# A change to a kernel

A Trainium2 kernel in raw Bass. Each change is traced through the code before it is run; then its result is given, and at the end why.

## The inputs

From the reference program:

~~~python
D_MODEL = 1024
BATCH = 1
SEQ = 512
DEPTH = 1
HEAD_DIM = 64
A_HEADS = 4
IDX_HEADS = 8
IDX_DIM = 32
DSA_TOPK_MAX = 256
B_HEADS = 4
B_KV_HEADS = 2
WINDOW = 128
C_HEADS = 4
MOBA_BLOCK = 256
MOBA_TOPK = 3
MOBA_Q_CHUNK = 64
D_HEADS = 4
Q_BLOCK = 128
N_BRANCH = 4
BRANCH_WIDTH = 4 * HEAD_DIM
PEER_HEADS = 8
N_KEYS = 128
N_EXPERTS = N_KEYS * N_KEYS
PEER_QDIM = 128
PEER_TOPK = 16
PEER_CHUNK = 128
LN_EPS = 1e-5
NEG_INF = -1e30
DEEPNORM_ALPHA = (2 * DEPTH) ** 0.25
DEEPNORM_BETA = (8 * DEPTH) ** -0.25
IN_WIDTHS = (
    A_HEADS * HEAD_DIM, HEAD_DIM, HEAD_DIM,
    IDX_HEADS * IDX_DIM, IDX_DIM, IDX_HEADS,
    B_HEADS * HEAD_DIM, B_KV_HEADS * HEAD_DIM, B_KV_HEADS * HEAD_DIM,
    C_HEADS * HEAD_DIM, C_HEADS * HEAD_DIM, C_HEADS * HEAD_DIM,
    D_HEADS * HEAD_DIM, D_HEADS * HEAD_DIM, D_HEADS * HEAD_DIM,
    N_BRANCH * D_MODEL,
)
IN_COLS = sum(IN_WIDTHS)
V_COLUMN_GROUPS = (2, 8, 11, 14)
kernel_name = 'hybrid_dsa_swa_moba_stickbreak_peer'
def setup_inputs(seed: int = 0) -> dict:
    key = jax.random.key(seed)
    ks = jax.random.split(key, 13)
    nrm = lambda k, shape: jax.random.normal(k, shape, jnp.float32)
    x = nrm(ks[0], (BATCH, SEQ, D_MODEL))
    bounds = np.concatenate([[0], np.cumsum(IN_WIDTHS)])
    col_scale = np.ones((IN_COLS,), np.float32)
    for gi in V_COLUMN_GROUPS:
        col_scale[bounds[gi]:bounds[gi + 1]] = DEEPNORM_BETA
    w_in = nrm(ks[1], (DEPTH, D_MODEL, IN_COLS)) * (D_MODEL ** -0.5) * jnp.asarray(col_scale)
    w_branch = nrm(ks[2], (DEPTH, N_BRANCH, BRANCH_WIDTH, D_MODEL)) * (BRANCH_WIDTH ** -0.5 * DEEPNORM_BETA)
    w_out = nrm(ks[3], (DEPTH, D_MODEL, D_MODEL)) * (D_MODEL ** -0.5 * DEEPNORM_BETA)
    attn_sinks = 0.5 * nrm(ks[4], (DEPTH, B_HEADS))
    ln1_g = 1.0 + 0.02 * nrm(ks[5], (DEPTH, D_MODEL))
    ln1_b = 0.02 * nrm(ks[6], (DEPTH, D_MODEL))
    peer_wq = nrm(ks[7], (DEPTH, D_MODEL, PEER_HEADS * PEER_QDIM)) * (D_MODEL ** -0.5)
    peer_subkeys = nrm(ks[8], (DEPTH, PEER_HEADS, 2, N_KEYS, PEER_QDIM // 2)) * ((PEER_QDIM // 2) ** -0.5)
    peer_u = nrm(ks[9], (DEPTH, N_EXPERTS, D_MODEL)) * (D_MODEL ** -0.5 * DEEPNORM_BETA)
    peer_v = nrm(ks[10], (DEPTH, N_EXPERTS, D_MODEL)) * ((PEER_HEADS * PEER_TOPK) ** -0.5 * DEEPNORM_BETA)
    ln2_g = 1.0 + 0.02 * nrm(ks[11], (DEPTH, D_MODEL))
    ln2_b = 0.02 * nrm(ks[12], (DEPTH, D_MODEL))
    return {'x': x, 'w_in': w_in, 'w_branch': w_branch, 'w_out': w_out, 'attn_sinks': attn_sinks,
            'ln1_g': ln1_g, 'ln1_b': ln1_b, 'peer_wq': peer_wq, 'peer_subkeys': peer_subkeys,
            'peer_u': peer_u, 'peer_v': peer_v, 'ln2_g': ln2_g, 'ln2_b': ln2_b}
def setup_inputs(seed=0):
    import zlib
    import numpy as np
    out = dict(_drawn_inputs(seed))
    spreads = {}
    factors = {'attn_sinks': 8.0,
     'ln1_g': 2.697,
     'ln1_b': 2.731,
     'peer_wq': 4.89,
     'peer_subkeys': 4.872,
     'peer_u': 5.183,
     'peer_v': 4.875,
     'ln2_g': 2.827,
     'ln2_b': 2.887}
    for name, (base, spread) in spreads.items():
        noise = np.random.default_rng([zlib.crc32(name.encode()), seed]).standard_normal(out[name].shape)
        drawn = base * np.exp(spread * noise) if base else spread * noise
        out[name] = jnp.asarray(drawn.astype(out[name].dtype))
    for name, factor in factors.items():
        out[name] = (out[name] * factor).astype(out[name].dtype)
    return out
~~~

## The kernel

This version passes the check below. Parts that the changes do not touch are left out, as marked.

~~~python
import concourse.bass as bass
from concourse import mybir
F32 = mybir.dt.float32
F32R = mybir.dt.float32r
U32 = mybir.dt.uint32
ALU = mybir.AluOpType
ACT = mybir.ActivationFunctionType
P = 128
S = 512
NT = S // P
DM = 1024
KC = DM // P
HD = 64
SCALE = HD ** -0.5
NH = 4
IH, ID = 8, 32
IDX_SCALE = (IH * ID) ** -0.5
TOPK = 128
EH, EK = 8, 16
NK = 128
ALPHA = 2.0 ** 0.25
EPS = 1e-5
BIG = 1.0e30
UNSEEN = -2.0e38
TAKEN = -3.0e38
SLOPES = [2.0 ** (-8.0 * i / 12) for i in range(1, 13)]
N_IDX = 3
N_FIRST = N_IDX + 6
N_FILL = 29
N_ATT = N_FIRST + N_FILL
N_MERGE = 24
U_OUT = N_ATT + N_MERGE
U_WQ = U_OUT + KC
U_EXP = U_WQ + KC
U_VAL = U_EXP + P
U_END = U_VAL + P
RAW = 4
HI_AHEAD = 3
LO_AHEAD = 2
TOK = 32
BANK_EXP = N_ATT + 16
DT = S - P
NB = DT // TOK
N_QUAD = DT // 4
FIRST_UNITS, ROUTE_UNITS, MARK_UNITS = 16, 12, 16
TAIL = FIRST_UNITS + 3 * (ROUTE_UNITS + MARK_UNITS)
MARK_DOTS = 12
U_SLOTS, V_SLOTS = 4, 6
V_GELU = 19
def routed_at(j):
    return FIRST_UNITS + (j - 1) * (ROUTE_UNITS + MARK_UNITS)
def lo_plan():
    plan, pool, dve = {}, 0, 0
    for n in range(U_EXP + LO_AHEAD, U_END):
        k = n - LO_AHEAD - U_EXP
        if k < FIRST_UNITS or (k < TAIL and (k - FIRST_UNITS) % (ROUTE_UNITS + MARK_UNITS) < ROUTE_UNITS):
            pool += 1
            plan[n] = ("pool", pool)
        else:
            dve += 1
            plan[n] = ("dve", dve)
    return plan
HEADS = [("C", h) for h in range(NH)] + [("D", h) for h in range(NH)] + \
        [("B", h) for h in range(NH)] + [("A", h) for h in range(NH)]
Y_SLOT = {"A": 0, "B": 2, "C": 4, "D": 6}
SET = {"C": 0, "B": 0, "D": 6, "A": 6}
SLOPE = {"A": SLOPES[0::3], "B": SLOPES[1::3], "C": SLOPES[2::3]}
V_CHUNK = {"A": 0, "C": 1, "D": 3, "B": 5}
UNITS = [("proj", s) for s in (6, 7, 9)] + [("proj", s) for s in range(6)] + \
# ... lines 70 to 73 left out
V_UNITS = {2: (9, 0), 7: (4, 1), 8: (5, 2), 13: (10, 3), 14: (11, 4), 20: (4, 5)}
QK_DONE = {"C": 7, "D": 13, "B": 20, "A": 27}
MERGE = []
# ... lines 77 to 81 left out
Y_SPLIT = {(12, 1): (0, 1), (13, 0): (2,), (13, 1): (3,), (14, 0): (4,), (14, 1): (5,), (15, 0): (6,)}
def keys_of(kind, t):
    return (max(t - 1, 0) * P, (1 if t == 0 else 2) * P) if kind == "B" else (0, (t + 1) * P)
def row_at(kind, t):
    return 2 * P * t if kind == "B" else P * t * (t + 1) // 2
def col_at(kt):
    return S * kt - P * kt * (kt - 1) // 2
# ... lines 89 to 100 left out
        by = "dve" if what[0] == "u" and HEADS[what[1]][0] == "D" else "act"
# ... lines 102 to 105 left out
def peer_block(nc, xT, x_rows, w_units, u_units, v_rows, u_rows, sinks, ln1_g, ln1_b, subk, ln2_g, ln2_b,
# ... lines 107 to 110 left out
    def at(name, kb, shape, dt=F32):
        return nc.alloc_sbuf_tensor_at(name, shape, dt, offset=base + int(kb * 1024))
# ... lines 113 to 117 left out
    R = 80
# ... lines 119 to 135 left out
    iota = at("iota", R + 124, [P, P])
# ... lines 137 to 168 left out
    c_col = at("c_col", R + 11.5, [P, EH * EK], U32)
    pick = at("pick", R + 12, [P, 3, P])
    i_T = at("i_T", R + 13.5, [P, 2, P])
    g_hi = at("g_hi", R + 14.5, [P, P], F32R)
    g_lo = at("g_lo", R + 15, [P, P], F32R)
    g_sum = at("g_sum", R + 15.5, [P, 2, EH])
    left = at("left", R + 16, [P, 2, 4, P], F32R)
    right = at("right", R + 20, [P, 2, 4, 2, P], F32R)
    gelu_t = at("gelu_t", R + 32, [P, 2, DT])
    stage = [at(f"stage{i}", R + 84 + 16 * i, [P, P, TOK]) for i in range(2)]
    eid = at("eid", R + 121.5, [P, P], U32)
    g_own = at("g_own", R + 122, [P, P])
    h_own = at("h_own", R + 122.5, [P, P])
    w_own = at("w_own", R + 123, [P, P])
    u_got = [at(f"u_got{i}", R + kb, [P, DM]) for i, kb in enumerate((28, 116, 36, 40))]
    v_got = [at(f"v_got{i}", R + 84 + 4 * i, [P, DM]) for i in range(V_SLOTS)]
    own = [at(f"own{i}", R + 108 + 4 * i, [P, DM]) for i in range(2)]
    gate_in = [at(f"gate_in{i}", R + 0 + 6 * i, [P, NB, 4, TOK]) for i in range(2)]
    gelu_in = [at(f"gelu_in{i}", R + 16 + 6 * i, [P, 4, DT]) for i in range(2)]
    gh_hi = at("gh_hi", R + 44, [P, 4, DT], F32R)
    gh_lo = at("gh_lo", R + 50, [P, 4, DT], F32R)
    gh = at("gh", R + 56, [P, 2, DT])
    ln2_gt = at("ln2_gt", R + 60, [P, DM])
    ln2_bt = at("ln2_bt", R + 64, [P, DM])
    ps = nc.alloc_psum_tensor("ps", [P, 8, S], F32)
    def sem(name):
        return nc.alloc_semaphore(name)
# ... lines 196 to 199 left out
    hi_done, lo_done, unit_done, bank_read = (sem(n) for n in ("hi_done", "lo_done", "unit_done", "bank_read"))
# ... lines 201 to 218 left out
    gelu_out = [sem(f"gelu_out{i}") for i in range(2)]
    route_step, gexp_in, gexp_done, pick_set, pickT_full, pickT_set = (sem(n) for n in (
        "route_step", "gexp_in", "gexp_done", "pick_set", "pickT_full", "pickT_set"))
    mark_set, gate_full, gate_read = sem("mark_set"), sem("gate_full"), sem("gate_read")
    stage_out = [sem(f"stage_out{i}") for i in range(2)]
    eid_set, dot_done, own_gelu, fma_done = (sem(n) for n in ("eid_set", "dot_done", "own_gelu", "fma_done"))
    u_in = [sem(f"u_in{i}") for i in range(U_SLOTS)]
    v_in = [sem(f"v_in{i}") for i in range(V_SLOTS)]
    gate_back = [sem(f"gate_back{i}") for i in range(2)]
    gelu_back = [sem(f"gelu_back{i}") for i in range(2)]
    gh_set, gh_hi_set, gh_lo_set, var2_set, std2_set, out_set = (sem(n) for n in (
        "gh_set", "gh_hi_set", "gh_lo_set", "var2_set", "std2_set", "out_set"))
    def wait_lo(engine, n):
        if n < U_EXP + LO_AHEAD:
            engine.wait_ge(lo_done, n + 1)
        else:
            by, count = lo_by[n]
            engine.wait_ge(lo_pool if by == "pool" else lo_dve, count)
    def pair_slot(p):
        return Y_SLOT[HEADS[2 * p][0]] + p % 2
    def branch_bank(c, n):
        return ps[:, (2 + n if c >= NH else (7, 6, 4, 5)[n] if c % 2 else (2, 3, 0, 1)[n]), :]
    def score_bank(s):
        return ps[:, 2 + s % 2, :]
    def softmax_index(u):
        return u if u < 4 else u - 4
    def keys_scored(u, i):
        return 3 - i if HEADS[u][0] == "D" else i
    with nc.Block() as block:
        @block.sync
        def _(sp):
            def load_unit(n, src):
                if n >= RAW:
                    wait_lo(sp, n - RAW)
                sp.dma_start(raw[:, n % RAW, :], src).then_inc(raw_in[n % RAW], 16)
            load_unit(0, w_units[0])
            for i in range(4):
                sp.dma_start(x_raw[:, 2 * i:2 * i + 2, :], xT[:, 2 * i:2 * i + 2, :]).then_inc(x_in[i], 16)
            for n in range(1, RAW):
                load_unit(n, w_units[n])
            sp.dma_start(sink_t, sinks.to_broadcast([P, NH])).then_inc(const_in, 16)
            for n in range(RAW, U_OUT):
                load_unit(n, w_units[n])
                if n == U_OUT - 6:
                    sp.wait_ge(y_lo_set, 8)
                    sp.dma_start(x_tok[:], x_rows.rearrange("(t p) d -> p t d", p=P)).then_inc(xtok_in, 16)
            for n in range(U_OUT, U_OUT + 4):
                load_unit(n, w_units[n])
            sp.wait_ge(unit_done, U_OUT)
            sp.dma_start(ln_g[:], ln1_g.to_broadcast([P, DM])).then_inc(ln_in, 16)
            sp.dma_start(ln_b[:], ln1_b.to_broadcast([P, DM])).then_inc(ln_in, 16)
            sp.wait_ge(sk_zero, 1)
            for half in range(2):
                sp.dma_start(sk_raw[HD * half:HD * half + HD, :, NK * half:NK * half + NK],
                             subk[half]).then_inc(sk_in, 16)
            for n in range(U_OUT + 4, U_EXP):
                load_unit(n, w_units[n])
            def load_gates(m):
                slot = m % 2
                if m >= 2:
                    sp.wait_ge(gh_set, 4 * (m - 1))
                for s in range(2):
                    sp.wait_ge(gelu_out[s], 32 * m + 32)
                sp.dma_start(gate_in[slot][:], gate_d[:, :, 4 * m:4 * m + 4, :].rearrange("b p j t -> p b j t"))\
                    .then_inc(gate_back[slot], 16)
                sp.dma_start(gelu_in[slot][:], gelu_d[4 * m:4 * m + 4].rearrange("j p t -> p j t"))\
                    .then_inc(gelu_back[slot], 16)
            for j in range(P):
                load_unit(U_EXP + j, u_units[j])
                if j == P - 12:
                    sp.wait_ge(gate_read, N_QUAD)
                    for s in range(2):
                        sp.wait_ge(stage_out[s], 16 * (NB // 2))
                    load_gates(0)
                    load_gates(1)
                    sp.dma_start(ln2_gt[:], ln2_g.to_broadcast([P, DM])).then_inc(ln2_in, 16)
                    sp.dma_start(ln2_bt[:], ln2_b.to_broadcast([P, DM])).then_inc(ln2_in, 16)
            for m in range(P // RAW):
                if m >= 2:
                    load_gates(m)
                for k in range(RAW):
                    load_unit(U_VAL + 4 * m + k, v_rows[:, 4 * m + k, :])
            for t in range(NT):
                if t < NT - 1:
                    sp.wait_ge(out_set, t + 1)
                else:
                    sp.wait_ge(last_set, 1)
                sp.dma_start(out[t * P:(t + 1) * P, :], x_tok[:, t, :]).then_inc(out_done, 16)
            sp.wait_ge(out_done, 16 * NT)
        @block.gpsimd
        def _(pool):
            step = [0]
            def link(ins):
                step[0] += 1
                ins.then_inc(const_step, 1)
                pool.wait_ge(const_step, step[0])
            def select(t, op, fill, base, pattern, mult):
                link(pool.affine_select(out=t, in_=t, compare_op=op, fill=fill, base=base, pattern=pattern,
                                        channel_multiplier=mult))
            def split_lo(n, in_loop=0):
                pool.wait_ge(hi_done, in_loop + n + 1)
                pool.tensor_tensor(w_lo[:, n % RAW, :], raw[:, n % RAW, :], w_hi[:, n % RAW, :].bitcast(F32),
                                   ALU.subtract).then_inc(lo_done, 1)
            def times_g(t, g_tile, norm_sem, done):
                pool.wait_ge(norm_sem, t + 1)
                pool.tensor_tensor(x_tok[:, t, :], x_tok[:, t, :], g_tile[:], ALU.mult).then_inc(done, 1)
# ... lines 325 to 344 left out
            link(pool.memset(neg_ones[:], -1.0))
            pool.iota(iota[:], pattern=[[1, P]], base=0, channel_multiplier=0, **exact).then_inc(consts, 1)
            for n in range(4, U_EXP + LO_AHEAD):
                if n in (U_WQ, U_WQ + 1):
# ... lines 349 to 354 left out
                if n == U_OUT + 4:
                    pool.wait_ge(unit_done, U_OUT)
                    pool.memset(sk_raw[:], 0.0).then_inc(sk_zero, 1)
                split_lo(n)
            def expert_lo(k):
                n = U_EXP + k + LO_AHEAD
                pool.wait_ge(hi_done, n + 1)
                pool.tensor_tensor(w_lo[:, n % RAW, :], raw[:, n % RAW, :], w_hi[:, n % RAW, :].bitcast(F32),
                                   ALU.subtract).then_inc(lo_pool, 1)
            def get_u(e):
                if e >= U_SLOTS:
                    pool.wait_ge(dot_done, e - U_SLOTS + 1)
                pool.indirect_dma_start(
                    out=u_got[e % U_SLOTS][:], out_offset=None, in_=u_rows,
                    in_offset=bass.IndirectOffsetOnAxis(ap=eid[:, e:e + 1], axis=0)).then_inc(u_in[e % U_SLOTS], 16)
            def get_v(e):
                if e >= V_SLOTS:
                    pool.wait_ge(fma_done, e - V_SLOTS + 1)
                pool.indirect_dma_start(
                    out=v_got[e % V_SLOTS][:], out_offset=None, in_=v_rows.rearrange("p a d -> (p a) d"),
                    in_offset=bass.IndirectOffsetOnAxis(ap=eid[:, e:e + 1], axis=0)).then_inc(v_in[e % V_SLOTS], 16)
            for k in range(FIRST_UNITS):
                expert_lo(k)
            pool.wait_ge(eid_set, 1)
            for e in range(U_SLOTS):
                get_u(e)
            for b in range(1, NT):
                for k in range(ROUTE_UNITS):
                    expert_lo(routed_at(b) + k)
                for i in range(MARK_DOTS):
                    get_u(U_SLOTS + MARK_DOTS * (b - 1) + i)
            for e in range(U_SLOTS + 3 * MARK_DOTS, P):
                get_u(e)
            for s in range(2):
                pool.wait_ge(stage_out[s], 16 * (NB // 2))
            for e in range(P):
                get_v(e)
            pool.wait_ge(ln2_in, 32)
            for t in range(NT - 1):
                times_g(t, ln2_gt, norm2_set, scaled2_set)
                pool.wait_ge(scaled2_set, t + 1)
                pool.tensor_tensor(x_tok[:, t, :], x_tok[:, t, :], ln2_bt[:], ALU.add).then_inc(out_set, 1)
        @block.scalar
        def _(act):
            def split_hi(n):
                act.wait_ge(raw_in[n % RAW], 16 * (n // RAW + 1))
                if n >= RAW:
                    act.wait_ge(unit_done, n - RAW + 1)
                act.activation(w_hi[:, n % RAW, :], raw[:, n % RAW, :], ACT.Copy).then_inc(hi_done, 1)
            def projected(n):
                kind, k = UNITS[n]
                act.wait_ge(unit_done, n + 1)
                act.activation(projT[:, k, :] if kind == "proj" else gates[:, k, :], ps[:, n % 2, :], ACT.Copy)\
                    .then_inc(bank_read, 1)
            def v_to_tokens(n):
                i = plan["v", n][0]
                act.wait_ge(tp_full, i + 1)
                act.activation(v_tok[:, V_UNITS[n][1]], ps[:, 4 + i % 2, :].rearrange("p (t c) -> p t c", t=NT),
                               ACT.Copy).then_inc(tp_read_act, 1)
# ... lines 414 to 462 left out
            def unit(n):
                if n + HI_AHEAD < U_END:
                    split_hi(n + HI_AHEAD)
                projected(n)
# ... lines 467 to 523 left out
            def root(t, var_sem, std_sem):
                act.wait_ge(var_sem, t + 1)
                act.activation(stdev[:, t:t + 1], var_eps[:, t:t + 1], ACT.Sqrt).then_inc(std_sem, 1)
            def hT_high(t):
                act.wait_ge(hT_full, t + 1)
                act.activation(tok_hi[:, :, t * P:(t + 1) * P],
                               ps[:, 2 * t:2 * t + 2, :].rearrange("p a (c q) -> p (a c) q", c=4), ACT.Copy)\
                    .then_inc(hT_hi, 1)
# ... lines 532 to 543 left out
            for h in range(EH):
                n = U_WQ + h
                if h >= 1:
                    split_hi(n + HI_AHEAD)
                act.wait_ge(unit_done, n + 1)
                act.activation(q_hi[:, h, :], ps[:, h, :], ACT.Copy).then_inc(q_hi_set, 1)
            for f in range(16):
                act.wait_ge(sub_full, f + 1)
                act.activation(sub[:, f // 4, S * (f % 4):S * (f % 4) + S], ps[:, 2 + f % 4, :], ACT.Copy)\
                    .then_inc(sub_set, 1)
            def expert_unit(j):
                n = U_EXP + j
                split_hi(n + HI_AHEAD)
                act.wait_ge(unit_done, n + 1)
                if j >= 2:
                    act.wait_ge(gelu_out[j % 2], 16 * (j // 2))
                act.activation(gelu_t[:, j % 2, :], ps[:, j % 2, 0:DT], ACT.Gelu).then_inc(bank_read, 1)
                act.wait_ge(bank_read, BANK_EXP + j + 1)
                act.dma_start(gelu_d[j], gelu_t[:, j % 2, :]).then_inc(gelu_out[j % 2], 16)
            def take_gates(q):
                body, quad = q // 8, q % 8
                act.wait_ge(gate_full, q + 1)
                if quad == 0 and body >= 2:
                    act.wait_ge(stage_out[body % 2], 16 * (body // 2))
                act.activation(stage[body % 2][:, :, 4 * quad:4 * quad + 4],
                               ps[:, 2 + q % 4, :].rearrange("p (t j) -> p j t", t=4), ACT.Copy).then_inc(gate_read, 1)
            def store_gates(body):
                act.wait_ge(gate_read, 8 * body + 8)
                act.dma_start(gate_d[body].rearrange("p j t -> p (j t)"),
                              stage[body % 2][:].rearrange("p j t -> p (j t)")).then_inc(stage_out[body % 2], 16)
            def gate_exp(b):
                act.wait_ge(gexp_in, b + 1)
                act.activation(pick[:, 2, :], pick[:, 2, :], ACT.Exp).then_inc(gexp_done, 1)
# ... lines 577 to 580 left out
            for b in range(1, NT):
                for k in range(ROUTE_UNITS):
                    expert_unit(routed_at(b) + k)
                    if k == 0 and b > 1:
                        store_gates(4 * (b - 1) - 1)
                    if k == ROUTE_UNITS - 3:
                        gate_exp(b)
                for k in range(MARK_UNITS):
                    expert_unit(routed_at(b) + ROUTE_UNITS + k)
                    if k % 4 == 0 and k > 0:
                        store_gates(4 * (b - 1) + k // 4 - 1)
                    for quad in (2 * k, 2 * k + 1):
                        take_gates(32 * (b - 1) + quad)
            def gh_high(j):
                act.wait_ge(gh_set, j + 1)
                if j >= 4:
                    act.wait_ge(unit_done, U_VAL + j - 3)
                act.activation(gh_hi[:, j % 4, :], gh[:, j % 2, :], ACT.Copy).then_inc(gh_hi_set, 1)
            for j in range(TAIL, P - 1):
                expert_unit(j)
                if j == TAIL:
                    store_gates(NB - 1)
            gh_high(0)
            gh_high(1)
            expert_unit(P - 1)
            for j in range(P):
                if U_VAL + j + HI_AHEAD < U_END:
                    split_hi(U_VAL + j + HI_AHEAD)
                if j + 2 < P:
                    gh_high(j + 2)
                if j == V_GELU:
                    act.wait_ge(dot_done, P)
                    act.activation(h_own[:], h_own[:], ACT.Gelu).then_inc(own_gelu, 1)
            for t in range(NT):
                root(t, var2_set, std2_set)
        @block.vector
        def _(dve):
            step = [0]
            def link(ins):
                step[0] += 1
                ins.then_inc(dve_step, 1)
                dve.wait_ge(dve_step, step[0])
            for c in range(0, KC, 2):
                dve.wait_ge(x_hi, c // 2 + 1)
                dve.tensor_tensor(tok_lo[:, c:c + 2, :], x_raw[:, c:c + 2, :], tok_hi[:, c:c + 2, :].bitcast(F32),
                                  ALU.subtract).then_inc(x_lo, 1)
            dve.wait_ge(const_in, 16)
            link(dve.tensor_scalar(sink8, sink_t, 1.0 / SCALE, None, ALU.mult))
# ... lines 629 to 728 left out
            def store_y(p):
                dve.wait_ge(pv_done, 2 * p + 2)
                dve.tensor_copy(y[:, pair_slot(p), :], ps[:, 6 + p % 2, :]).then_inc(y_set, 1)
            def y_low(p, y_):
                dve.wait_ge(y_hi_set, p + 1)
                dve.tensor_tensor(y_lo[pair_slot(p)][:], y_, y_hi[pair_slot(p)][:].bitcast(F32), ALU.subtract)\
                    .then_inc(y_lo_set, 1)
# ... lines 736 to 796 left out
            def plus_b(t, b_tile, scaled, done):
                dve.wait_ge(scaled, t + 1)
                dve.tensor_tensor(x_tok[:, t, :], x_tok[:, t, :], b_tile[:], ALU.add).then_inc(done, 1)
            def last_tile(g_tile, b_tile, done):
                link(dve.tensor_tensor(x_tok[:, NT - 1, :], x_tok[:, NT - 1, :], g_tile[:], ALU.mult))
                dve.tensor_tensor(x_tok[:, NT - 1, :], x_tok[:, NT - 1, :], b_tile[:], ALU.add).then_inc(done, 1)
# ... lines 803 to 835 left out
            def settled(ins):
                n_step[0] += 1
                ins.then_inc(route_step, 1)
                dve.wait_ge(route_step, n_step[0])
            def expert_lo(k):
                n = U_EXP + k + LO_AHEAD
                dve.wait_ge(hi_done, n + 1)
                dve.tensor_tensor(w_lo[:, n % RAW, :], raw[:, n % RAW, :], w_hi[:, n % RAW, :].bitcast(F32),
                                  ALU.subtract).then_inc(lo_dve, 1)
# ... lines 845 to 858 left out
            def route(b):
# ... lines 860 to 874 left out
                for h, p in halves:
                    ins = dve.max_index(i_top[:, h, p, 8:16], s_top[:, h, p, 8:16], work[:, h, p, :])
                settled(ins)
                settled(dve.tensor_tensor(
                    cand[:], s_top[:, :, 0, :].unsqueeze(3).to_broadcast([P, EH, EK, EK]),
                    s_top[:, :, 1, :].unsqueeze(2).to_broadcast([P, EH, EK, EK]), ALU.add))
                rows = cand[:].rearrange("p h a c -> p h (a c)")
# ... lines 882 to 893 left out
                dve.tensor_tensor(pick[:, 2, :].rearrange("p (h k) -> p h k", h=EH), c_top[:],
                                  c_top[:, :, 0:1].to_broadcast([P, EH, EK]), ALU.subtract).then_inc(gexp_in, 1)
                for h in range(EH):
                    ins = dve.max_index(c_pos[:, h, 8:16], c_top[:, h, 8:16], rows[:, h, :])
# ... lines 898 to 917 left out
                dve.tensor_tensor(to[:].rearrange("p (h k) -> p h k", h=EH), g,
                                  g_sum[:, 1, :].unsqueeze(2).to_broadcast([P, EH, EK]), ALU.mult)\
                    .then_inc(pick_set, 1)
            def spread_picks(b):
                dve.wait_ge(pickT_full, b)
                dve.tensor_copy(i_T[:], ps[:, 6, 0:2 * P].rearrange("p (a t) -> p a t", a=2))
                dve.tensor_copy(g_hi[:], ps[:, 6, 2 * P:3 * P]).then_inc(pickT_set, 1)
                dve.wait_ge(pickT_set, 2 * b - 1)
                dve.tensor_tensor(g_lo[:], ps[:, 6, 2 * P:3 * P], g_hi[:].bitcast(F32), ALU.subtract)\
                    .then_inc(pickT_set, 1)
                dve.wait_ge(pickT_set, 2 * b)
            def mark(q):
                s, quad = q % 2, q % 32
                if q >= 2:
                    dve.wait_ge(gate_full, q - 1)
                for t in range(4):
                    tok = slice(4 * quad + t, 4 * quad + t + 1)
                    dve.tensor_scalar(left[:, s, t, :], iota[:], i_T[:, 0, tok], None, ALU.is_equal)
                    dve.tensor_scalar(right[:, s, t, 0, :], iota[:], i_T[:, 1, tok], g_hi[:, tok].bitcast(F32),
                                      ALU.is_equal, ALU.mult)
                    ins = dve.tensor_scalar(right[:, s, t, 1, :], iota[:], i_T[:, 1, tok], g_lo[:, tok].bitcast(F32),
                                            ALU.is_equal, ALU.mult)
                ins.then_inc(mark_set, 1)
            def times_gelu(j):
                m = j // 4
                if j >= 2:
                    dve.wait_ge(gh_lo_set, j - 1)
                if j % 4 == 0:
                    dve.wait_ge(gate_back[m % 2], 16 * (m // 2 + 1))
                    dve.wait_ge(gelu_back[m % 2], 16 * (m // 2 + 1))
                dve.tensor_tensor(gh[:, j % 2, :].rearrange("p (b t) -> p b t", b=NB),
                                  gate_in[m % 2][:, :, j % 4, :],
                                  gelu_in[m % 2][:, j % 4, :].rearrange("p (b t) -> p b t", b=NB), ALU.mult)\
                    .then_inc(gh_set, 1)
            def gh_low(j):
                dve.wait_ge(gh_hi_set, j + 1)
                dve.tensor_tensor(gh_lo[:, j % 4, :], gh[:, j % 2, :], gh_hi[:, j % 4, :].bitcast(F32),
                                  ALU.subtract).then_inc(gh_lo_set, 1)
            dots, fmas = [0], [0]
            def dots_to(n):
                while dots[0] < min(n, P):
                    dot(dots[0])
                    dots[0] += 1
            def fmas_to(n):
                while fmas[0] < min(n, P):
                    if fmas[0] == 0:
                        dve.wait_ge(own_gelu, 1)
                        settled(dve.tensor_tensor(w_own[:], g_own[:], h_own[:], ALU.mult))
                    fma(fmas[0])
                    fmas[0] += 1
            route(0)
            for b in range(1, NT):
# ... lines 970 to 972 left out
                for k in range(MARK_UNITS):
                    if k > 0:
                        expert_lo(routed_at(b) + ROUTE_UNITS + k)
                    for quad in (2 * k, 2 * k + 1):
                        mark(32 * (b - 1) + quad)
                    dots_to(MARK_DOTS * (b - 1) + min(k, MARK_DOTS))
            for j in range(TAIL, P):
                expert_lo(j)
                if j == P - 4:
                    times_gelu(0)
                if j == P - 2:
                    times_gelu(1)
                    gh_low(0)
                dots_to(3 * MARK_DOTS + (12 * (j - TAIL + 1)) // 5)
            for j in range(P):
                if j + LO_AHEAD < P:
                    expert_lo(P + j)
                if j >= 1 and j + 1 < P:
                    times_gelu(j + 1)
                dots_to(P - 24 + (24 * (j + 1)) // (V_GELU + 1))
                if j > V_GELU + 1:
                    fmas_to(P * (j - V_GELU - 1) // (P - V_GELU - 2))
                if j >= 1:
                    gh_low(j)
            fmas_to(P)
            def add_ffn(t):
                if t == 0:
                    z = x_tok[:, 0, :]
                    dve.wait_ge(fma_done, P)
                    link(dve.scalar_tensor_tensor(z, z, ALPHA, own[0][:], ALU.mult, ALU.add))
                    link(dve.tensor_tensor(z, z, own[1][:], ALU.add))
                elif t < NT - 1:
                    dve.wait_ge(ffn_full, t)
                    add_sum(t)
                else:
                    dve.wait_ge(unit_done, U_END)
                    add_sum(t)
            ffn = (add_ffn, var2_set, std2_set, norm2_set)
# ... lines 1011 to 1015 left out
        def _(pe):
            def three(out_, l_hi, l_lo, r_hi, r_lo, start, stop):
                pe.matmul(out_, l_hi, r_hi, start=start, stop=False)
                pe.matmul(out_, l_hi, r_lo, start=False, stop=False)
                return pe.matmul(out_, l_lo, r_hi, start=False, stop=stop)
# ... lines 1021 to 1032 left out
            def att_unit(n):
                if n >= 2:
                    pe.wait_ge(bank_read, n - 1)
                project(n, n % 2)
# ... lines 1037 to 1251 left out
            for f in range(16):
# ... lines 1253 to 1260 left out
                last.then_inc(sub_full, 1)
            def expert_unit(j):
                if j >= 2:
                    pe.wait_ge(bank_read, BANK_EXP + j - 1)
                project(U_EXP + j, j % 2)
            def turn_picks(b):
                pe.wait_ge(pick_set, b + 1)
                for k in range(3):
                    last = pe.transpose(ps[:, 6, k * P:(k + 1) * P], pick[:, k, :], ident[:])
                last.then_inc(pickT_full, 1)
            def gates_of(q):
                s = q % 2
                pe.wait_ge(mark_set, q + 1)
                if q >= 4:
                    pe.wait_ge(gate_read, q - 3)
                for t in range(4):
                    to = ps[:, 2 + q % 4, t * P:(t + 1) * P]
                    pe.matmul(to, left[:, s, t, :], right[:, s, t, 0, :], start=True, stop=False)
                    last = pe.matmul(to, left[:, s, t, :], right[:, s, t, 1, :], start=False, stop=True)
                last.then_inc(gate_full, 1)
            for j in range(1, FIRST_UNITS):
                expert_unit(j)
# ... lines 1283 to 1293 left out
            def value_unit(j):
                n = U_VAL + j
                wait_lo(pe, n)
                pe.wait_ge(gh_lo_set, j + 1)
                for t in range(1, NT):
                    last = add_tile(n, t, gh_hi[:, j % 4, :], gh_lo[:, j % 4, :], j == 0, False, t - 1)
                last.then_inc(unit_done, 1)
            pe.wait_ge(gate_read, N_QUAD)
            for j in range(P - RAW):
# ... lines 1303 to 1305 left out
def _unit(w):
    return w.reshape(KC, P, P).transpose(1, 0, 2).reshape(P, DM)
def kernel(x, w_in, w_branch, w_out, attn_sinks, ln1_g, ln1_b, peer_wq, peer_subkeys,
# ... lines 1309 to 1319 left out
    def two(n):
        return [w[n][:, :P], w[n][:, P:]]
# ... lines 1322 to 1353 left out
    args = [nc.dram_tensor(k, v.shape, F32, kind="ExternalInput").ap() for k, v in arrays.items()]
    args.append(nc.dram_tensor("gelu_d", (P, P, DT), F32, kind="Internal").ap())
    args.append(nc.dram_tensor("gate_d", (NB, P, P, TOK), F32, kind="Internal").ap())
    args.append(nc.dram_tensor("out", (S, DM), F32, kind="ExternalOutput").ap())
# ... lines 1358 to 1361 left out
~~~

## The check

Each version is built for the chip and then run in the instruction-level simulator with its race detector on. The run must end, and the outputs must be finite and agree with the reference within bounds. A version can fail by a data race, a semaphore race, a deadlock, NaN or inf, wrong values, a read of memory that it has not written, or a refusal by the build. The simulator fills memory that was never written with NaN and refuses most reads of bytes that still belong to an earlier tile.

## Change 1, to the kernel above

~~~diff
--- before.py
+++ after.py
@@ -42,11 +42,14 @@
 DT = S - P
 NB = DT // TOK
 N_QUAD = DT // 4
-FIRST_UNITS, ROUTE_UNITS, MARK_UNITS = 16, 12, 16
+FIRST_UNITS, ROUTE_UNITS, MARK_UNITS = 16, 14, 16
 TAIL = FIRST_UNITS + 3 * (ROUTE_UNITS + MARK_UNITS)
-MARK_DOTS = 12
-U_SLOTS, V_SLOTS = 4, 6
-V_GELU = 19
+MARK_DOTS = 16
+TAIL_DOTS = 92
+U_SLOTS, V_SLOTS = 5, 6
+V_GELU = 20
+KEPT = 8
+GATE_GROUP, GELU_GROUP = 16, 4
 def routed_at(j):
     return FIRST_UNITS + (j - 1) * (ROUTE_UNITS + MARK_UNITS)
 def lo_plan():
@@ -60,6 +63,8 @@
             dve += 1
             plan[n] = ("dve", dve)
     return plan
+def right_by(q):
+    return ("dve", q // 4 + 1) if q % 4 == 3 else ("act", q + 1 - (q + 1) // 4)
 HEADS = [("C", h) for h in range(NH)] + [("D", h) for h in range(NH)] + \
         [("B", h) for h in range(NH)] + [("A", h) for h in range(NH)]
 Y_SLOT = {"A": 0, "B": 2, "C": 4, "D": 6}
@@ -169,27 +174,27 @@
     c_col = at("c_col", R + 11.5, [P, EH * EK], U32)
     pick = at("pick", R + 12, [P, 3, P])
     i_T = at("i_T", R + 13.5, [P, 2, P])
-    g_hi = at("g_hi", R + 14.5, [P, P], F32R)
-    g_lo = at("g_lo", R + 15, [P, P], F32R)
+    g_T = at("g_T", R + 14.5, [P, P])
     g_sum = at("g_sum", R + 15.5, [P, 2, EH])
-    left = at("left", R + 16, [P, 2, 4, P], F32R)
-    right = at("right", R + 20, [P, 2, 4, 2, P], F32R)
+    match = at("match", R + 0, [P, 4, 4, P])
+    left = at("left", R + 16, [P, 4, 4, P])
+    right = at("right", R + 24, [P, 4, 4, P])
     gelu_t = at("gelu_t", R + 32, [P, 2, DT])
     stage = [at(f"stage{i}", R + 84 + 16 * i, [P, P, TOK]) for i in range(2)]
     eid = at("eid", R + 121.5, [P, P], U32)
     g_own = at("g_own", R + 122, [P, P])
     h_own = at("h_own", R + 122.5, [P, P])
     w_own = at("w_own", R + 123, [P, P])
-    u_got = [at(f"u_got{i}", R + kb, [P, DM]) for i, kb in enumerate((28, 116, 36, 40))]
+    u_got = [at(f"u_got{i}", R + kb, [P, DM]) for i, kb in enumerate((36, 40, 116, 44, 48))]
     v_got = [at(f"v_got{i}", R + 84 + 4 * i, [P, DM]) for i in range(V_SLOTS)]
     own = [at(f"own{i}", R + 108 + 4 * i, [P, DM]) for i in range(2)]
-    gate_in = [at(f"gate_in{i}", R + 0 + 6 * i, [P, NB, 4, TOK]) for i in range(2)]
-    gelu_in = [at(f"gelu_in{i}", R + 16 + 6 * i, [P, 4, DT]) for i in range(2)]
-    gh_hi = at("gh_hi", R + 44, [P, 4, DT], F32R)
-    gh_lo = at("gh_lo", R + 50, [P, 4, DT], F32R)
-    gh = at("gh", R + 56, [P, 2, DT])
-    ln2_gt = at("ln2_gt", R + 60, [P, DM])
-    ln2_bt = at("ln2_bt", R + 64, [P, DM])
+    gate_in = [at("gate_in0", R + 0, [P, NB, GATE_GROUP, TOK]), at("gate_in1", 48, [P, NB, GATE_GROUP, TOK])]
+    gelu_in = [at(f"gelu_in{i}", R + 56 + 6 * i, [P, GELU_GROUP, DT]) for i in range(2)]
+    gh_hi = at("gh_hi", R + 24, [P, 4, DT], F32R)
+    gh_lo = at("gh_lo", R + 30, [P, 4, DT], F32R)
+    gh = at("gh", R + 52, [P, 2, DT])
+    ln2_gt = at("ln2_gt", 72, [P, DM])
+    ln2_bt = at("ln2_bt", 76, [P, DM])
     ps = nc.alloc_psum_tensor("ps", [P, 8, S], F32)
     def sem(name):
         return nc.alloc_semaphore(name)
@@ -219,7 +224,8 @@
     gelu_out = [sem(f"gelu_out{i}") for i in range(2)]
     route_step, gexp_in, gexp_done, pick_set, pickT_full, pickT_set = (sem(n) for n in (
         "route_step", "gexp_in", "gexp_done", "pick_set", "pickT_full", "pickT_set"))
-    mark_set, gate_full, gate_read = sem("mark_set"), sem("gate_full"), sem("gate_read")
+    match_set, right_act, right_dve, gate_full, gate_read = (sem(n) for n in (
+        "match_set", "right_act", "right_dve", "gate_full", "gate_read"))
     stage_out = [sem(f"stage_out{i}") for i in range(2)]
     eid_set, dot_done, own_gelu, fma_done = (sem(n) for n in ("eid_set", "dot_done", "own_gelu", "fma_done"))
     u_in = [sem(f"u_in{i}") for i in range(U_SLOTS)]
@@ -273,31 +279,48 @@
                              subk[half]).then_inc(sk_in, 16)
             for n in range(U_OUT + 4, U_EXP):
                 load_unit(n, w_units[n])
-            def load_gates(m):
-                slot = m % 2
-                if m >= 2:
-                    sp.wait_ge(gh_set, 4 * (m - 1))
+            def load_gates(g, part):
+                if g >= 2:
+                    sp.wait_ge(gh_set, GATE_GROUP * (g - 1))
+                slot = g % 2
+                if g == 0:
+                    half = GATE_GROUP // 2
+                    first = (P - KEPT, 0)[part]
+                    sp.dma_start(gate_in[slot][:, :, half * part:half * part + half, :],
+                                 gate_d[:, :, first:first + half, :].rearrange("b p j t -> p b j t"))\
+                        .then_inc(gate_back[slot], 16)
+                else:
+                    first = GATE_GROUP * g - KEPT
+                    sp.dma_start(gate_in[slot][:, 3 * part:3 * part + 3, :, :],
+                                 gate_d[3 * part:3 * part + 3, :, first:first + GATE_GROUP, :]
+                                 .rearrange("b p j t -> p b j t")).then_inc(gate_back[slot], 16)
+            def load_gelu(m):
+                sp.wait_ge(gh_set, GELU_GROUP * (m - 1))
                 for s in range(2):
-                    sp.wait_ge(gelu_out[s], 32 * m + 32)
-                sp.dma_start(gate_in[slot][:], gate_d[:, :, 4 * m:4 * m + 4, :].rearrange("b p j t -> p b j t"))\
-                    .then_inc(gate_back[slot], 16)
-                sp.dma_start(gelu_in[slot][:], gelu_d[4 * m:4 * m + 4].rearrange("j p t -> p j t"))\
-                    .then_inc(gelu_back[slot], 16)
+                    sp.wait_ge(gelu_out[s], 16 * (2 * m - 2))
+                first = GELU_GROUP * m - KEPT
+                sp.dma_start(gelu_in[m % 2][:], gelu_d[:, first:first + GELU_GROUP, :])\
+                    .then_inc(gelu_back[m % 2], 16)
             for j in range(P):
                 load_unit(U_EXP + j, u_units[j])
-                if j == P - 12:
+                if j == P - 8:
                     sp.wait_ge(gate_read, N_QUAD)
                     for s in range(2):
                         sp.wait_ge(stage_out[s], 16 * (NB // 2))
-                    load_gates(0)
-                    load_gates(1)
+                    load_gates(0, 0)
+                if j == P - 4:
+                    load_gates(0, 1)
+            for j in range(P):
+                load_unit(U_VAL + j, v_rows[:, (j - KEPT) % P, :])
+                if j == 5:
+                    sp.wait_ge(unit_done, U_VAL)
                     sp.dma_start(ln2_gt[:], ln2_g.to_broadcast([P, DM])).then_inc(ln2_in, 16)
                     sp.dma_start(ln2_bt[:], ln2_b.to_broadcast([P, DM])).then_inc(ln2_in, 16)
-            for m in range(P // RAW):
-                if m >= 2:
-                    load_gates(m)
-                for k in range(RAW):
-                    load_unit(U_VAL + 4 * m + k, v_rows[:, 4 * m + k, :])
+                if j % GELU_GROUP == 0 and j >= 8 and j // GELU_GROUP < P // GELU_GROUP:
+                    load_gelu(j // GELU_GROUP)
+                at_group = (j + 10) % GATE_GROUP
+                if j >= 6 and at_group < 8 and at_group % 2 == 0 and (j + 10) // GATE_GROUP < P // GATE_GROUP:
+                    load_gates((j + 10) // GATE_GROUP, at_group // 2)
             for t in range(NT):
                 if t < NT - 1:
                     sp.wait_ge(out_set, t + 1)
@@ -364,6 +387,8 @@
             def get_u(e):
                 if e >= U_SLOTS:
                     pool.wait_ge(dot_done, e - U_SLOTS + 1)
+                elif e == 3:
+                    pool.wait_ge(pick_set, 2)
                 pool.indirect_dma_start(
                     out=u_got[e % U_SLOTS][:], out_offset=None, in_=u_rows,
                     in_offset=bass.IndirectOffsetOnAxis(ap=eid[:, e:e + 1], axis=0)).then_inc(u_in[e % U_SLOTS], 16)
@@ -376,11 +401,14 @@
             for k in range(FIRST_UNITS):
                 expert_lo(k)
             pool.wait_ge(eid_set, 1)
-            for e in range(U_SLOTS):
+            for e in range(3):
                 get_u(e)
             for b in range(1, NT):
                 for k in range(ROUTE_UNITS):
                     expert_lo(routed_at(b) + k)
+                if b == 1:
+                    for e in range(3, U_SLOTS):
+                        get_u(e)
                 for i in range(MARK_DOTS):
                     get_u(U_SLOTS + MARK_DOTS * (b - 1) + i)
             for e in range(U_SLOTS + 3 * MARK_DOTS, P):
@@ -551,15 +579,28 @@
                 act.wait_ge(sub_full, f + 1)
                 act.activation(sub[:, f // 4, S * (f % 4):S * (f % 4) + S], ps[:, 2 + f % 4, :], ACT.Copy)\
                     .then_inc(sub_set, 1)
+            def gelu_of(j):
+                act.wait_ge(unit_done, U_EXP + j + 1)
+                kept = j - (P - KEPT)
+                if kept >= 0:
+                    to = gelu_in[kept // GELU_GROUP][:, kept % GELU_GROUP, :]
+                    act.activation(to, ps[:, j % 2, 0:DT], ACT.Gelu).then_inc(bank_read, 1)
+                else:
+                    if j >= 2:
+                        act.wait_ge(gelu_out[j % 2], 16 * (j // 2))
+                    act.activation(gelu_t[:, j % 2, :], ps[:, j % 2, 0:DT], ACT.Gelu).then_inc(bank_read, 1)
+                    act.wait_ge(bank_read, BANK_EXP + j + 1)
+                    act.dma_start(gelu_d[:, j, :], gelu_t[:, j % 2, :]).then_inc(gelu_out[j % 2], 16)
             def expert_unit(j):
-                n = U_EXP + j
-                split_hi(n + HI_AHEAD)
-                act.wait_ge(unit_done, n + 1)
-                if j >= 2:
-                    act.wait_ge(gelu_out[j % 2], 16 * (j // 2))
-                act.activation(gelu_t[:, j % 2, :], ps[:, j % 2, 0:DT], ACT.Gelu).then_inc(bank_read, 1)
-                act.wait_ge(bank_read, BANK_EXP + j + 1)
-                act.dma_start(gelu_d[j], gelu_t[:, j % 2, :]).then_inc(gelu_out[j % 2], 16)
+                split_hi(U_EXP + j + HI_AHEAD)
+                gelu_of(j)
+            def scale_match(q):
+                s, quad = q % 4, q % 32
+                act.wait_ge(match_set, q + 1)
+                for t in range(4):
+                    tok = slice(4 * quad + t, 4 * quad + t + 1)
+                    ins = act.activation(right[:, s, t, :], match[:, s, t, :], ACT.Copy, scale=g_T[:, tok])
+                ins.then_inc(right_act, 1)
             def take_gates(q):
                 body, quad = q // 8, q % 8
                 act.wait_ge(gate_full, q + 1)
@@ -567,6 +608,8 @@
                     act.wait_ge(stage_out[body % 2], 16 * (body // 2))
                 act.activation(stage[body % 2][:, :, 4 * quad:4 * quad + 4],
                                ps[:, 2 + q % 4, :].rearrange("p (t j) -> p j t", t=4), ACT.Copy).then_inc(gate_read, 1)
+                if quad == 7:
+                    store_gates(body)
             def store_gates(body):
                 act.wait_ge(gate_read, 8 * body + 8)
                 act.dma_start(gate_d[body].rearrange("p j t -> p (j t)"),
@@ -582,32 +625,37 @@
                 for k in range(ROUTE_UNITS):
                     expert_unit(routed_at(b) + k)
                     if k == 0 and b > 1:
-                        store_gates(4 * (b - 1) - 1)
+                        take_gates(32 * (b - 1) - 2)
+                        take_gates(32 * (b - 1) - 1)
                     if k == ROUTE_UNITS - 3:
                         gate_exp(b)
                 for k in range(MARK_UNITS):
-                    expert_unit(routed_at(b) + ROUTE_UNITS + k)
-                    if k % 4 == 0 and k > 0:
-                        store_gates(4 * (b - 1) + k // 4 - 1)
-                    for quad in (2 * k, 2 * k + 1):
-                        take_gates(32 * (b - 1) + quad)
+                    j, q = routed_at(b) + ROUTE_UNITS + k, 32 * (b - 1) + 2 * k
+                    if k > 0:
+                        take_gates(q - 2)
+                        take_gates(q - 1)
+                    split_hi(U_EXP + j + HI_AHEAD)
+                    for quad in (q, q + 1):
+                        if right_by(quad)[0] == "act":
+                            scale_match(quad)
+                    gelu_of(j)
             def gh_high(j):
                 act.wait_ge(gh_set, j + 1)
                 if j >= 4:
                     act.wait_ge(unit_done, U_VAL + j - 3)
                 act.activation(gh_hi[:, j % 4, :], gh[:, j % 2, :], ACT.Copy).then_inc(gh_hi_set, 1)
-            for j in range(TAIL, P - 1):
+            for j in range(TAIL, P):
                 expert_unit(j)
                 if j == TAIL:
-                    store_gates(NB - 1)
-            gh_high(0)
-            gh_high(1)
-            expert_unit(P - 1)
+                    take_gates(N_QUAD - 2)
+                    take_gates(N_QUAD - 1)
+                if j >= P - 3:
+                    gh_high(j - (P - 3))
             for j in range(P):
                 if U_VAL + j + HI_AHEAD < U_END:
                     split_hi(U_VAL + j + HI_AHEAD)
-                if j + 2 < P:
-                    gh_high(j + 2)
+                if j + 3 < P:
+                    gh_high(j + 3)
                 if j == V_GELU:
                     act.wait_ge(dot_done, P)
                     act.activation(h_own[:], h_own[:], ACT.Gelu).then_inc(own_gelu, 1)
@@ -875,6 +923,8 @@
                 for h, p in halves:
                     ins = dve.max_index(i_top[:, h, p, 8:16], s_top[:, h, p, 8:16], work[:, h, p, :])
                 settled(ins)
+                if b > 1:
+                    dve.wait_ge(gate_full, 32 * (b - 1))
                 settled(dve.tensor_tensor(
                     cand[:], s_top[:, :, 0, :].unsqueeze(3).to_broadcast([P, EH, EK, EK]),
                     s_top[:, :, 1, :].unsqueeze(2).to_broadcast([P, EH, EK, EK]), ALU.add))
@@ -920,34 +970,39 @@
                     .then_inc(pick_set, 1)
             def spread_picks(b):
                 dve.wait_ge(pickT_full, b)
-                dve.tensor_copy(i_T[:], ps[:, 6, 0:2 * P].rearrange("p (a t) -> p a t", a=2))
-                dve.tensor_copy(g_hi[:], ps[:, 6, 2 * P:3 * P]).then_inc(pickT_set, 1)
-                dve.wait_ge(pickT_set, 2 * b - 1)
-                dve.tensor_tensor(g_lo[:], ps[:, 6, 2 * P:3 * P], g_hi[:].bitcast(F32), ALU.subtract)\
-                    .then_inc(pickT_set, 1)
-                dve.wait_ge(pickT_set, 2 * b)
+                if b > 1:
+                    dve.wait_ge(gate_full, 32 * (b - 1))
+                settled(dve.tensor_copy(i_T[:], ps[:, 6, 0:2 * P].rearrange("p (a t) -> p a t", a=2)))
+                dve.tensor_copy(g_T[:], ps[:, 6, 2 * P:3 * P]).then_inc(pickT_set, 1)
+                dve.wait_ge(pickT_set, b)
             def mark(q):
-                s, quad = q % 2, q % 32
-                if q >= 2:
-                    dve.wait_ge(gate_full, q - 1)
-                for t in range(4):
-                    tok = slice(4 * quad + t, 4 * quad + t + 1)
-                    dve.tensor_scalar(left[:, s, t, :], iota[:], i_T[:, 0, tok], None, ALU.is_equal)
-                    dve.tensor_scalar(right[:, s, t, 0, :], iota[:], i_T[:, 1, tok], g_hi[:, tok].bitcast(F32),
-                                      ALU.is_equal, ALU.mult)
-                    ins = dve.tensor_scalar(right[:, s, t, 1, :], iota[:], i_T[:, 1, tok], g_lo[:, tok].bitcast(F32),
-                                            ALU.is_equal, ALU.mult)
-                ins.then_inc(mark_set, 1)
+                s, quad = q % 4, q % 32
+                if q >= 4:
+                    dve.wait_ge(gate_full, q - 3)
+                tok = slice(4 * quad, 4 * quad + 4)
+                numbers = iota[:].unsqueeze(1).to_broadcast([P, 4, P])
+                dve.tensor_tensor(left[:, s, :, :], numbers, i_T[:, 0, tok].unsqueeze(2).to_broadcast([P, 4, P]),
+                                  ALU.is_equal)
+                dve.tensor_tensor(match[:, s, :, :], numbers, i_T[:, 1, tok].unsqueeze(2).to_broadcast([P, 4, P]),
+                                  ALU.is_equal).then_inc(match_set, 1)
+                if right_by(q)[0] == "dve":
+                    dve.wait_ge(match_set, q + 1)
+                    dve.tensor_tensor(right[:, s, :, :], match[:, s, :, :],
+                                      g_T[:, tok].unsqueeze(2).to_broadcast([P, 4, P]), ALU.mult)\
+                        .then_inc(right_dve, 1)
             def times_gelu(j):
-                m = j // 4
+                g, m = j // GATE_GROUP, j // GELU_GROUP
                 if j >= 2:
                     dve.wait_ge(gh_lo_set, j - 1)
-                if j % 4 == 0:
-                    dve.wait_ge(gate_back[m % 2], 16 * (m // 2 + 1))
-                    dve.wait_ge(gelu_back[m % 2], 16 * (m // 2 + 1))
+                if j % GATE_GROUP == 0:
+                    dve.wait_ge(gate_back[g % 2], 64 * (g // 2 + 1) - (32 if g % 2 == 0 else 0))
+                if j < KEPT:
+                    dve.wait_ge(bank_read, BANK_EXP + P - KEPT + j + 1)
+                elif j % GELU_GROUP == 0:
+                    dve.wait_ge(gelu_back[m % 2], 16 * (m // 2))
                 dve.tensor_tensor(gh[:, j % 2, :].rearrange("p (b t) -> p b t", b=NB),
-                                  gate_in[m % 2][:, :, j % 4, :],
-                                  gelu_in[m % 2][:, j % 4, :].rearrange("p (b t) -> p b t", b=NB), ALU.mult)\
+                                  gate_in[g % 2][:, :, j % GATE_GROUP, :],
+                                  gelu_in[m % 2][:, j % GELU_GROUP, :].rearrange("p (b t) -> p b t", b=NB), ALU.mult)\
                     .then_inc(gh_set, 1)
             def gh_low(j):
                 dve.wait_ge(gh_hi_set, j + 1)
@@ -975,25 +1030,27 @@
                         expert_lo(routed_at(b) + ROUTE_UNITS + k)
                     for quad in (2 * k, 2 * k + 1):
                         mark(32 * (b - 1) + quad)
-                    dots_to(MARK_DOTS * (b - 1) + min(k, MARK_DOTS))
+                    dots_to(MARK_DOTS * (b - 1) + k + 1)
             for j in range(TAIL, P):
                 expert_lo(j)
-                if j == P - 4:
-                    times_gelu(0)
-                if j == P - 2:
-                    times_gelu(1)
-                    gh_low(0)
-                dots_to(3 * MARK_DOTS + (12 * (j - TAIL + 1)) // 5)
+                if j >= P - 3:
+                    if j == P - 3:
+                        for i in range(2):
+                            dve.wait_ge(gelu_out[i], 16 * (P - KEPT) // 2)
+                    times_gelu(j - (P - 3))
+                dots_to(3 * MARK_DOTS + (TAIL_DOTS - 3 * MARK_DOTS) * (j - TAIL + 1) // (P - TAIL))
+                if j >= P - 2:
+                    gh_low(j - (P - 2))
             for j in range(P):
                 if j + LO_AHEAD < P:
                     expert_lo(P + j)
-                if j >= 1 and j + 1 < P:
-                    times_gelu(j + 1)
-                dots_to(P - 24 + (24 * (j + 1)) // (V_GELU + 1))
-                if j > V_GELU + 1:
-                    fmas_to(P * (j - V_GELU - 1) // (P - V_GELU - 2))
-                if j >= 1:
-                    gh_low(j)
+                if j + 3 < P:
+                    times_gelu(j + 3)
+                dots_to(TAIL_DOTS + (P - TAIL_DOTS) * (j + 1) // (V_GELU + 1))
+                if j > V_GELU + 2:
+                    fmas_to(P * (j - V_GELU - 2) // (P - V_GELU - 3))
+                if j + 2 < P:
+                    gh_low(j + 2)
             fmas_to(P)
             def add_ffn(t):
                 if t == 0:
@@ -1269,14 +1326,14 @@
                     last = pe.transpose(ps[:, 6, k * P:(k + 1) * P], pick[:, k, :], ident[:])
                 last.then_inc(pickT_full, 1)
             def gates_of(q):
-                s = q % 2
-                pe.wait_ge(mark_set, q + 1)
+                s = q % 4
+                by, count = right_by(q)
+                pe.wait_ge(right_act if by == "act" else right_dve, count)
                 if q >= 4:
                     pe.wait_ge(gate_read, q - 3)
                 for t in range(4):
-                    to = ps[:, 2 + q % 4, t * P:(t + 1) * P]
-                    pe.matmul(to, left[:, s, t, :], right[:, s, t, 0, :], start=True, stop=False)
-                    last = pe.matmul(to, left[:, s, t, :], right[:, s, t, 1, :], start=False, stop=True)
+                    last = pe.matmul(ps[:, 2 + q % 4, t * P:(t + 1) * P], left[:, s, t, :], right[:, s, t, :],
+                                     start=True, stop=True)
                 last.then_inc(gate_full, 1)
             for j in range(1, FIRST_UNITS):
                 expert_unit(j)
~~~

### Trace

1. Hunks in order.
 - Constants: `ROUTE_UNITS` 14, `MARK_DOTS` 16, five u slots, `V_GELU` 20, `KEPT` 8; `TAIL` = 16+3·30 = 106.
 - `right_by` names who scales quad q.
 - Buffers, in KB past R: `match` 0–8, `g_T` 14.5–15, `left` 16–24, `right` 24–32, u slots at 36, 40, 116, 44, 48; `gate_in0` 0–24, `gelu_in` 56–68, `gh_hi` 24–30, `gh_lo` 30–36, `gh` 52–55. At absolute 48–80: `gate_in1`, `ln2_gt`, `ln2_bt`.
 - Semaphores: `match_set`, `right_act`, `right_dve` replace `mark_set`; one more `u_in`.
 - SP: `load_gates` in parts, `load_gelu`, v rows rotated by 8.
 - Pool: `get_u` 3 and 4 wait for `pick_set` 2.
 - ACT: `gelu_of`, `scale_match`, later `take_gates`, earlier `gh_high`.
 - DVE: new `mark`, `spread_picks`, `times_gelu` and pacing.
 - PE: one plain fp32 matmul per token.

2. Marking ring. For q=0, DVE writes `left` and `match` slot 0, then `match_set` is 1; ACT scales four tokens, `right_act` 1. For q=3 DVE waits `match_set` 4 before reading `match`, then `right_dve` 1. For q=4 `right_by` gives act, 5−1=4, the fourth ACT quad. For q=95 it gives dve, 24. Counts agree.
 Can slot 0 be overwritten early at q=4? `dve.wait_ge(gate_full, q - 3)` needs gates 0 finished; PE waited for that quad's `right`, hence its `match` read. ACT's write of `right` follows `match_set` 5. The `left` write has no semaphore of its own, but precedes `match` on DVE, whose queue the Trainium skill's PSUM page calls strict FIFO, and PE reaches it through ACT or `right_dve`. Ordered.

3. Operands. The tensor_tensor inputs are two partition-0 SBUF patterns with step-0 broadcasts. ACT Copy takes a `[P,1]` fp32 scale, which the skill's ScalarE page allows as a pointer operand. `left` and `right` are both F32, so no mixed matmul. Four starting matmuls share a bank, and the PSUM page says a start clears bits, not data; each column range is written once with no later accumulation. Legal.

4. `g_T` and `i_T`. `i_T` is settled, `g_T` raises `pickT_set` once per b, and DVE waits for b before marking. ACT reads `g_T` only after `match_set`. Overwrite at b=2 waits `gate_full` 32, so every old ACT read is over.

5. `match` against route temporaries. Their addresses and much of `route` are left out. The added wait before `cand` covers all previous `match` readers. Deadlock at that wait? PE's quad 31 needs `gate_read` 28; ACT took 26 and 27 at k=14 and takes 28, 29 at k=15. It needs `right_dve` from `mark(31)`, already issued. It closes as far as printed.

6. ACT order in a mark trip: take q−2, q−1; split; scale q, q+1; gelu. PE's order is in left-out lines, but scaling precedes the gelu wait, so either placement of gates and unit can advance. Quads 30 and 31 are taken at the next route's k=0, and 94, 95 at `TAIL`; each body is stored once, at quad 7, and 12 bodies give `stage_out` 96 each.

7. u slots. Slots at 44 and 48 need route(1) finished: `elif e == 3` waits `pick_set` 2, and 4 follows on Pool. Pool did its 14 lows first, so ACT can reach `gate_exp` at k=11. In batch b the last `get_u` waits `dot_done` 16b; DVE reaches `dots_to` 16b at k=15. Whether route(2) and (3) use 44–52 is in left-out lines; the wait's form suggests token tile 1's scores there.

8. `gate_in0` over `match`, `pick`, `g_T`, `left`: SP at j=120 waits `gate_read` 96 and both `stage_out` 96. All marking readers precede `gate_read` 96. The second part goes out at j=124. `times_gelu(0)` waits 64−32=32, both parts. Group 1 waits 64, group 2 waits 96 = 32+64, group 3 waits 128. Group 2's increments start only after `gh_set` 16, so none mixes with group 0's.

9. Order of experts. Value unit 0 loads row 120 and reads gate index 0, filled from 120; j=8 reads index 8, filled from 0; j=16 reads group 1, first 8. Kept gelu 120+j sits at slot j//4, index j%4, as read. `load_gelu(2)` fetches rows 0–3. Writer and reader both index `gelu_d` partition first. Consistent.

10. gelu waits. m=2 needs `gelu_out` 32 each, two stores per parity; m=31 needs 960, which is all 60. Same-parity stores are serialised by `gelu_out[j % 2], 16 * (j // 2)`. Reuse waits `gh_set` 4(m−1); DVE waits 16·(m//2), so 16 for m=2 and 3. For j<8, `BANK_EXP + 120 + j + 1` is exactly the kept gelu.

11. Does `gh_lo` (30–36) hit `gelu_t` (32–35)? Yes in bytes, but at j=P−3 DVE waits both `gelu_out` at 960 before `gh_low(0)` at P−2. `gh_hi` over `right` follows `gh_set` 1, itself behind `gate_back` and `gate_read` 96. `gh_low(0)` waits `gh_hi_set` 1.

12. `gate_in1` and ln2 at 48–80: occupants left out. SP waits `unit_done, U_VAL` at j=5, before ln2 and before group 1 at j=6, 8, 10, 12, so the u projection's operands are free there.

13. Pipeline cycles. DVE 126 runs `expert_lo(126)` needing hi U_VAL, split by ACT at 125; its `gh_low(0)` needs ACT's `gh_high(0)`, after unit 125. DVE 127's `times_gelu(2)` needs `gh_lo_set` 1, just produced. Middle trip: `times_gelu(16)` at DVE j=13 needs group 1 part 3 at SP j=12, which needs low U_VAL+8 from DVE j=6. `times_gelu(8)` at j=5 needs SP j=8, which needs low U_VAL+4 from j=2. Group 2 at SP 22–28 serves DVE j=29. Last: group 7 at j=102–108 serves DVE j=109. No cycle.

14. Dot and fma pacing: tail 48+2·22=92; then 92+36·21//21=128 at j=20. ACT waits `dot_done` 128 at j=20 after `gh_high(23)`, while DVE's j=20 dots follow `times_gelu(23)`; `gh_low(22)` needs ACT j=19. fmas start at j=23 and reach 128 at j=127.

15. No fault appears in the printed lines. The riskiest access is `gh_lo` over `gelu_t`, closed by the wait on `gelu_out` 960; second is 48–80, closed by `unit_done, U_VAL`. Residual risk is in hidden addresses. The forecast is that the version passes.

Verdict before the run: it passes the check (chance of passing: 80 in 100).

### Result

The version passed the check. It also gave the right result on a Trainium2 chip.

## Why change 1 passed

A near version deadlocked:

~~~text
DeadlockException: Deadlock detected!
simulate(): machine quiescent with 44 timeline(s) still parked — deadlock:
  core 0 I-1375: parked on SemWait { wait: SyncWait { sync_type: semaphore, id: 186, ant_name: Some("dot_done"), wait_mode: sem_ge_imm, wait_value: Some(16), wait_reg: None }, receive_overhead_ns: 8 }
  core 0 I-13790: parked on SemWait { wait: SyncWait { sync_type: semaphore, id: 168, ant_name: Some("lo_pool"), wait_mode: sem_ge_imm, wait_value: Some(31), wait_reg: None }, receive_overhead_ns: 29 }
~~~

From that version to this one:

~~~diff
--- before.py
+++ after.py
@@ -1031,5 +1031,5 @@
                     for quad in (2 * k, 2 * k + 1):
                         mark(32 * (b - 1) + quad)
-                    dots_to(MARK_DOTS * (b - 1) + min(k, MARK_DOTS))
+                    dots_to(MARK_DOTS * (b - 1) + k + 1)
             for j in range(TAIL, P):
                 expert_lo(j)
~~~

The tightest place is the lockstep between Pool's gathers and DVE's dots.

In mark batch b the last `get_u(U_SLOTS + MARK_DOTS * (b - 1) + i)` has e = 5 + 16(b−1) + 15 = 16b + 4. By `pool.wait_ge(dot_done, e - U_SLOTS + 1)` it waits for 16b. This version's `dots_to(MARK_DOTS * (b - 1) + k + 1)` issues dot number 16b at k=15, inside the same batch.

The near version's `min(k, MARK_DOTS)` reaches only 15, since `MARK_UNITS` is 16. Pool then parks on `dot_done` 16, as the message prints. Pool's first batch gives 16 + 14 = 30 `lo_pool` increments; the 31st is the first `expert_lo` of b=2, queued behind that gather. The other wait that the message shows, of 44 parked timelines, is `lo_pool` 31.

The sixteenth dot would come only at b=2, k=0, behind DVE's routing for b=2. That routing likely waits for ACT's `gate_exp(2)`, placed after unit 57, while unit 48 needs the 31st lo. The lines joining these are left out.

In the passing kernel before, `MARK_DOTS` was 12: its last gather waited 15 − 4 + 1 = 12, and `min(k, MARK_DOTS)` reached 12 at k=12. The rule comes from the code's counts, confirmed by the message.

The trace in hindsight. Step 7 decided it: "the last `get_u` waits `dot_done` 16b; DVE reaches `dots_to` 16b at k=15". Both counts recompute. It did not follow what one dot fewer would do, though the near version shows there is no slack.



Steps 5, 6, 7 and 12 rested on left-out lines: the route temporaries, PE's order, and the occupants of 44–52 and of absolute 48–80. The pass on simulator and chip settles those doubts for this schedule. In step 2 the order of the `left` write rests on DVE's strict FIFO; no semaphore of its own covers it.

To carry over. When a change retunes how many gathers and consuming steps each phase issues on two engines, compute the last wait value of the phase and check that the other engine issues that many increments before its next wait that depends on what the first engine has queued behind that last wait.
